# A change to a kernel

A Trainium2 kernel in Tile. Each change is traced through the code before it is run; then its result is given, and at the end why.

## The inputs

From the reference program:

~~~python
D_MODEL = 1024
BATCH = 1
SEQ = 256
DEPTH = 2
HG_HEADS = 4
HG_DK = 128
HG_DV = 128
HG_WIDTH = HG_HEADS * HG_DV
HG_CHUNK = 64
DA_HEADS = 4
DA_HEAD_DIM = 64
DA_V_DIM = 2 * DA_HEAD_DIM
DA_WIDTH = DA_HEADS * DA_V_DIM
Q_BLOCK = 128
D_FF = 2816
N_EXPERTS = 8
TOP_K = 2
D_FF_EXPERT = 3584
N_DENSE = (DEPTH + 1) // 2
N_MOE = DEPTH // 2
ADA_CHUNKS = 6
EPS = 1e-6
IN_SIZES = (HG_HEADS * HG_DK, HG_HEADS * HG_DK, HG_WIDTH, HG_WIDTH,
            DA_HEADS * 2 * DA_HEAD_DIM, DA_HEADS * 2 * DA_HEAD_DIM, DA_WIDTH,
            D_MODEL, D_MODEL)
D_IN = sum(IN_SIZES)
kernel_name = "hybrid_hgrn2_diffattn_moe_adaln"
_drawn_inputs = setup_inputs
def setup_inputs(seed: int = 0) -> dict:
    key = jax.random.key(seed)
    ks = jax.random.split(key, 24)
    f32 = jnp.float32
    D = D_MODEL
    def nrm(k, shape, scale):
        return jax.random.normal(k, shape, f32) * scale
    def gain(k, shape):
        return 1.0 + 0.05 * jax.random.normal(k, shape, f32)
    return {
        "x": nrm(ks[0], (BATCH, SEQ, D), 1.0),
        "c": nrm(ks[1], (BATCH, D), 1.0),
        "ada_w": nrm(ks[2], (DEPTH, D, ADA_CHUNKS * D), 0.5 * D ** -0.5),
        "ada_b": nrm(ks[3], (DEPTH, ADA_CHUNKS * D), 0.02),
        "norm_mix_g": gain(ks[4], (DEPTH, D)),
        "norm_ffn_g": gain(ks[5], (DEPTH, D)),
        "w_in": nrm(ks[6], (DEPTH, D, D_IN), D ** -0.5),
        "hgrn_lb_logits": nrm(ks[7], (DEPTH, HG_HEADS * HG_DK), 0.5),
        "hgrn_norm_g": gain(ks[8], (DEPTH, HG_DV)),
        "da_qnorm_g": gain(ks[9], (DEPTH, DA_HEAD_DIM)),
        "da_knorm_g": gain(ks[10], (DEPTH, DA_HEAD_DIM)),
        "da_lambda": nrm(ks[11], (DEPTH, 4, DA_HEAD_DIM), 0.1),
        "da_subln_g": gain(ks[12], (DEPTH, DA_V_DIM)),
        "w_branch_a": nrm(ks[13], (DEPTH, HG_WIDTH, D), HG_WIDTH ** -0.5),
        "w_branch_b": nrm(ks[14], (DEPTH, DA_WIDTH, D), DA_WIDTH ** -0.5),
        "w_out": nrm(ks[15], (DEPTH, D, D), D ** -0.5),
        "ffn_w1": nrm(ks[16], (N_DENSE, D, D_FF), D ** -0.5),
        "ffn_w3": nrm(ks[17], (N_DENSE, D, D_FF), D ** -0.5),
        "ffn_w2": nrm(ks[18], (N_DENSE, D_FF, D), D_FF ** -0.5),
        "moe_router": nrm(ks[19], (N_MOE, D, N_EXPERTS), D ** -0.5),
        "moe_w1": nrm(ks[20], (N_MOE, N_EXPERTS, D, D_FF_EXPERT), D ** -0.5),
        "moe_w3": nrm(ks[21], (N_MOE, N_EXPERTS, D, D_FF_EXPERT), D ** -0.5),
        "moe_w2": nrm(ks[22], (N_MOE, N_EXPERTS, D_FF_EXPERT, D), D_FF_EXPERT ** -0.5),
    }
def setup_inputs(seed=0):
    import zlib
    import numpy as np
    out = dict(_drawn_inputs(seed))
    spreads = {}
    factors = {'hgrn_norm_g': 4.492,
     'da_qnorm_g': 5.262,
     'da_knorm_g': 4.406,
     'da_lambda': 2.669,
     'da_subln_g': 4.607}
    for name, (base, spread) in spreads.items():
        noise = np.random.default_rng([zlib.crc32(name.encode()), seed]).standard_normal(out[name].shape)
        drawn = base * np.exp(spread * noise) if base else spread * noise
        out[name] = __import__('jax').numpy.asarray(drawn.astype(out[name].dtype))
    for name, factor in factors.items():
        out[name] = (out[name] * factor).astype(out[name].dtype)
    return out
~~~

## The kernel

This version passes the check below. Parts that the changes do not touch are left out, as marked.

~~~python
import math
from contextlib import ExitStack, contextmanager, nullcontext
import concourse.bass as bass
import concourse.tile as tile
from concourse import mybir
from concourse._compat import with_exitstack
F32 = mybir.dt.float32
F32R = mybir.dt.float32r
U8 = mybir.dt.uint8
U32 = mybir.dt.uint32
I32 = mybir.dt.int32
AF = mybir.ActivationFunctionType
ALU = mybir.AluOpType
AX = mybir.AxisListType
P = 128
D = 1024
S = 256
NT = S // P
KD = D // P
DEPTH = 2
HEADS = 4
HD = 64
DFF = 2816
DFE = 3584
NE = 8
EPS = 1e-6
LEVELS = (1, 2, 4, 8, 16, 32, 64)
# ... lines 28 to 34 stand in the diff
ORDER = ("rfsiqktgvao3b012", "rfgqktsvai2ob103")
ADA = {(0, 0): "tttttttt", (0, 1): "vvvvtvvv", (0, 2): "vvvtvvvv", (1, 0): "vvvvvvvv", (1, 1): "vvvvvvvv", (1, 2): "vtvvvvvv"}
QUEUES = (((0, 1), (0, 2)), ((1, 0), (1, 1)), ((1, 2),), ())
RATES = (1, 3, 3, 1)
DELAYS = (2, 8, 4, 0)
SLOTS = {"mix": {"r": 7, "a": 6}, "ffn": {"r": 12}}
@with_exitstack
def hybrid_trunk(ctx: ExitStack, tc: tile.TileContext, x, c, ada_w, ada_b, norm_mix_g, norm_ffn_g, w_in, lb_logits,
                 hgrn_norm_g, qnorm_g, knorm_g, da_lambda, subln_g, w_branch_a, w_branch_b, w_out, ffn_w1, ffn_w3,
                 ffn_w2, moe_router, moe_w1, moe_w3, moe_w2, k_ident, k_alibi, k_levels, k_upper, k_iota,
                 out, upto=99):
    nc = tc.nc
    v_, s_, g_, t_ = nc.vector, nc.scalar, nc.gpsimd, nc.tensor
    PSUM = bass.MemoryType.PSUM
    const = ctx.enter_context(tc.tile_pool(name="const", bufs=1))
    keep = ctx.enter_context(tc.tile_pool(name="keep", bufs=2))
    hp = ctx.enter_context(tc.tile_pool(name="hp", bufs=4))
    gp = ctx.enter_context(tc.tile_pool(name="gp", bufs=4))
    rawp = ctx.enter_context(tc.tile_pool(name="rawp", bufs=RAW_BUFS))
    splp = ctx.enter_context(tc.tile_pool(name="splp", bufs=SPLIT_BUFS))
# ... lines 55 to 61 left out
    def nm(s):
        uid[0] += 1
        return f"{s}_{uid[0]}"
    def w4(name, dt=F32, tag="r"):
        if tag == "h":
            return hp.tile([P, 1024], dt, tag="h", name=nm(name))
        if tag == "g":
            return gp.tile([P, 4 * (S + 2)], dt, tag="g", name=nm(name))[:, :1024]
        return phase[0].tile([P, 1024], dt, tag=tag, name=nm(name), bufs=SLOTS[phase[1]][tag])
    turn_mm = [0]
    def mm():
        turn_mm[0] += 1
        if turn_mm[0] % 3 == 0 and turn_mm[0] > 0:
            return adp.tile([P, 512], F32, tag="mm3", name=nm("mm"))
        return mmp.tile([P, 512], F32, tag="mm", name=nm("mm"))
    def ms():
        return msp.tile([P, 512], F32, tag="ms", name=nm("ms"))
    phase = [None, None]
    def at():
        return atp.tile([P, 512], F32, tag="at", name=nm("at"))
    def small(shape, name, dt=F32, bufs=None, pool=None):
        return (pool or phase[0]).tile(shape, dt, tag=name, name=nm(name), **({"bufs": bufs} if bufs else {}))
    @contextmanager
    def new_phase(name):
        with tc.tile_pool(name=nm(name), bufs=2) as pool:
            phase[:] = [pool, name]
            yield
# ... lines 89 to 91 left out
    def load(src, raw=None, **dims):
        if raw is None:
            raw = rawp.tile([P, 2048], F32, tag="raw", name=nm("raw"))
        if dims:
            n = src.shape[1] * src.shape[2]
            ins = nc.sync.dma_start(raw[:, :n].rearrange("p (k f) -> p k f", **dims), src)
            first_load.append(ins.ins)
        else:
            nc.sync.dma_start(raw, src)
        return raw
# ... lines 102 to 105 left out
    def split(r):
        dims = list(r.shape[1:])
        n = 1
        for d in dims:
            n *= d
        wh = splp.tile([P, 1024], F32R, tag="wh", name=nm("wh"))[:, :n]
        wl = splp.tile([P, 1024], F32R, tag="wl", name=nm("wl"))[:, :n]
        if len(dims) == 2:
            wh, wl = (q.rearrange("p (a b) -> p a b", a=dims[0]) for q in (wh, wl))
        for op, pieces in zip("ad", PIECES[phase[1]]):
            for i in range(pieces):
                c = slice(i * r.shape[1] // pieces, (i + 1) * r.shape[1] // pieces)
                if op == "a":
                    s_.activation(wh[:, c], r[:, c], AF.Copy)
                else:
                    v_.tensor_tensor(wl[:, c], r[:, c], wh[:, c].bitcast(F32), op=ALU.subtract)
        return wh, wl
    def cols_src(w, k0, c0, nk, ncols):
        return w[k0 * P:(k0 + nk) * P, c0:c0 + ncols].rearrange("(k p) f -> p k f", p=P)
    def three(ps, xh, xl, wh, wl, first, last, x_is_moving):
        for i, (a, b) in enumerate(((xh, wh), (xh, wl), (xl, wh))):
            lhs, rhs = (b, a) if x_is_moving else (a, b)
            t_.matmul(ps, lhsT=lhs, rhs=rhs, start=first and i == 0, stop=last and i == 2)
    xT = [const.tile([P, 4, S], F32, name=f"xT{h}") for h in range(2)]
    ident = const.tile([P, P], F32, name="ident")
# ... lines 131 to 143 left out
    for r0, src in ((R_QN, qnorm_g), (R_KN, knorm_g)):
        for half in range(2):
# ... lines 146 to 156 left out
    def ada_steps(l, r):
        got = {}
        wv = ada_w[l].rearrange("(p k) f -> k p f", k=KD)[:, :, r * 2048:(r + 1) * 2048]
        bias = bcol[:, l * 48 + r * 16:l * 48 + r * 16 + 16].rearrange("p (q j) -> p q j", j=4)
        halves = 2 if (l, r) == (0, 0) else 1
        w = 512 // halves
        def step(k):
            if k == 0:
                got["ps"] = [adp.tile([P, 512], F32, tag="ada", name=nm("ada"))] + [at() for _ in range(halves - 1)]
# ... lines 166 to 169 left out
            if k == KD - 1 and halves == 2:
                raw = rawp.tile([P, 2048], F32, tag="raw", name=nm("raw"))
# ... lines 172 to 174 left out
            else:
                raw = load(wv[k])
# ... lines 177 to 186 left out
            for h, acc in enumerate(got["ps"]):
# ... lines 188 to 190 left out
                if k == KD - 1:
                    row, ps = got["row"], ms()
                    v_.tensor_copy(row[:, h * w:(h + 1) * w], acc[:, :w])
                    js = range(h * 4 // halves, (h + 1) * 4 // halves)
                    for i, j in enumerate(js):
                        t_.transpose(ps[:, i * P:(i + 1) * P], row[:, j * P:(j + 1) * P], ident)
                    js = slice(js[0], js[-1] + 1)
# ... lines 198 to 233 left out
    def norm_T(rb, gain, sc, sh, xr=None):
        gm = small([P, KD], "gm", pool=keep)
        hs, ls = ([w4(n, F32R, "h").rearrange("p (k t) -> p k t", k=4) for _ in range(2)] for n in ("hh", "hl"))
        for part in ((0, 1), (2, 3)) if xr else ((0, 1, 2, 3),):
            js = slice(part[0], part[-1] + 1)
            gv, scv, av = (q.rearrange("p (h i) -> p h i", i=4)[:, :, js] for q in (gm, sc, gain))
            v_.scalar_tensor_tensor(gv, scv, 1.0, av, op0=ALU.add, op1=ALU.mult)
            for k in [4 * h + i for h in range(2) for i in part]:
                h, i = k // 4, k % 4
                hi, lo = hs[h], ls[h]
# ... lines 244 to 255 left out
    def proj_T(w, c0, xh, xl, nk, evac, ncols, order=None):
        cw, n_ = 512 if nk == 4 else 256, xh[0].shape[2]
        for b0 in range(0, ncols, cw):
            ps = {}
            for k0 in range(0, nk, 8):
                kn = min(8, nk - k0)
                raw = load(cols_src(w, k0, c0 + b0, kn, cw), k=kn)[:, :kn * cw].rearrange("p (k f) -> p k f", k=kn)
                fill()
                uw = cw // 2
                for u in range(2):
                    wh, wl = split(raw[:, :, u * uw:(u + 1) * uw])
                    for g in range(uw // P):
# ... lines 268 to 270 left out
                        for n, k in enumerate(order or range(kn)):
                            kk = k0 + k
# ... lines 273 to 276 left out
    def proj_N(w, c0, xh, xl, evac):
        ps = [mm() for _ in range(NT)]
        for k0 in range(0, KD, 4):
            raw = load(cols_src(w, k0, c0, 4, 512), k=4)
            fill()
            for h in range(2):
                wh, wl = split(raw[:, h * 1024:(h + 1) * 1024])
                for t in range(NT):
                    tok = slice(t * P, (t + 1) * P)
                    for k in range(2):
                        kk = k0 + 2 * h + k
# ... lines 288 to 337 left out
    v_.tensor_tensor(lmx, lb0, lb1, op=ALU.max)
# ... lines 339 to 357 left out
        hi = heads(w4("oh", F32R, tag))
        lo = heads(w4("ol", F32R, tag))
# ... lines 360 to 377 left out
    def mixer(l, norm, early, rb):
# ... lines 379 to 384 left out
        def parts(early_too=False):
# ... lines 386 to 448 left out
        def scores():
# ... lines 450 to 459 left out
            used = 0
            for li, H in enumerate(LEVELS):
# ... lines 462 to 464 left out
                first, second = pairs(kq, H)[:, :, 0, :], pairs(q, H)[:, :, 1, :]
# ... lines 466 to 502 left out
        def attention(bq):
# ... lines 504 to 507 left out
            nk = (bq + 1) * P
            po = ms()
            for hp in range(HEADS // 2):
                pr = small([P, 2, 2, S], "pr")
                for cc in range(2):
                    ps = at().rearrange("p (h s) -> p h s", h=2)[:, :, :nk]
                    rows_ = slice(cc * HD, (cc + 1) * HD)
# ... lines 515 to 529 left out
                for i in range(2):
# ... lines 531 to 534 left out
                    pt = at()
# ... lines 536 to 557 left out
        yh, yl = [], []
        for i in range(2):
            a, bb = gates[0][i], gates[1][i]
            hi, lo = heads(w4("yh", F32R, "h")), heads(w4("yl", F32R, "h"))
# ... lines 562 to 573 left out
    def unnormed(gain, sc, sh):
        gm = small([P, KD], "gmu", pool=keep, bufs=1)
        v_.scalar_tensor_tensor(gm, sc, 1.0, gain, op0=ALU.add, op1=ALU.mult)
        hs, ls = ([gp.tile([P, 4 * (S + 2)], F32R, tag="g", name=nm(n)).rearrange("p (k t) -> p k t", k=4) for _ in range(2)]
                  for n in ("xh", "xl"))
        for h in range(2):
            hi, lo, b = hs[h][:, :, S:], ls[h][:, :, S:], sh[:, 4 * h:4 * h + 4].unsqueeze(2).broadcast_to((P, 4, 2))
            s_.activation(hi, b, AF.Copy)
            v_.tensor_tensor(lo, b, hi.bitcast(F32), op=ALU.subtract)
        def then(g, xk):
            hi, lo = (q[g // 4][:, g % 4, :S] for q in (hs, ls))
# ... lines 585 to 600 left out
    def dense_ffn(early, rb, norm, l):
        scaled = scaler(rb)
        hh, hl = [], []
        for g0 in range(0, DFF // P, 2):
# ... lines 605 to 610 left out
            sa = small([P, 2, S], "sa")
            hi, lo = (q[-1][:, g0 % 4:g0 % 4 + 2, :] for q in (hh, hl))
            def ev_s(g, ps, sa=sa):
                z, b = scaled(ps)
                s_.activation(sa[:, g, :], z, AF.Silu, bias=b)
            proj_T(ffn_w1[0], g0 * P, xh, xl, KD, ev_s, 256)
            def ev_u(g, ps, sa=sa, hi=hi, lo=lo):
                if ps.shape[1] > S:
                    z, b = scaled(ps)
                    v_.scalar_tensor_tensor(sa[:, g, :], z, b, sa[:, g, :], op0=ALU.add, op1=ALU.mult)
                else:
                    v_.tensor_tensor(sa[:, g, :], sa[:, g, :], ps, op=ALU.mult)
                s_.activation(hi[:, g, :], sa[:, g, :], AF.Copy)
                v_.tensor_tensor(lo[:, g, :], sa[:, g, :], hi[:, g, :].bitcast(F32), op=ALU.subtract)
            proj_T(ffn_w3[0], g0 * P, xh, xl, KD, ev_u, 256)
# ... lines 626 to 632 left out
    def natural(t, j, ps):
        for k in range(4):
            t_.transpose(ps[:, k * P:(k + 1) * P], xT[j][:, k, t * P:(t + 1) * P], ident)
    def store(xs):
        for t in range(NT):
            nc.sync.dma_start(out[0, t * P:(t + 1) * P, :], xs[t])
    def moe(y, l, pdp):
        gain, sc, sh = pcol[:, R_FFN + 8 * l:R_FFN + 8 * l + 8], ada[l, 2]["col"][:, 0:8], ada[l, 1]["col"][:, 8:16]
        gm = small([P, KD], "gm", pool=keep)
        v_.scalar_tensor_tensor(gm, sc, 1.0, gain, op0=ALU.add, op1=ALU.mult)
        rg = small([P, KD, NE], "rg", bufs=1)
        v_.tensor_tensor(rg, router, gm.unsqueeze(2).broadcast_to((P, KD, NE)), op=ALU.mult)
        rsh = small([P, KD, NE], "rsh", bufs=1)
        v_.tensor_tensor(rsh, router, sh.unsqueeze(2).broadcast_to((P, KD, NE)), op=ALU.mult)
        rsum = small([P, NE], "rsum", bufs=1)
        v_.tensor_reduce(rsum, rsh.rearrange("p k e -> p e k"), axis=AX.X, op=ALU.add)
        ps = at()
        t_.matmul(ps[:, :NE], lhsT=ones, rhs=rsum, start=True, stop=True)
        rc = small([P, NE], "rc", bufs=1)
        v_.tensor_copy(rc, ps[:, :NE])
        row = small([P, 512], "sa")
        nc.sync.dma_start(row, ada_b[l, 4096:].rearrange("(q f) -> q f", q=4).unsqueeze(1).broadcast_to((4, 32, 512)))
        v_.tensor_tensor(row, row, ada[l, 2]["row"], op=ALU.add)
        grow = small([P, 512], "sa")[:2 * 32, :]
        nc.sync.dma_start(grow, norm_ffn_g[l].rearrange("(q f) -> q f", q=2).unsqueeze(1).broadcast_to((2, 32, 512)))
        v_.scalar_tensor_tensor(grow, row[:2 * 32, :], 1.0, grow, op0=ALU.add, op1=ALU.mult)
        gmb = to_bcast(grow, 0, w4("gmb", tag="g"))
        g2b = to_bcast(row, 2, small([P, D], "g2b", bufs=1))
        lp = [ms() for _ in range(NT)]
        xs = [small([P, D], "xs") for _ in range(NT)]
        xg = [small([P, D], "xg") for _ in range(NT)]
        def turn(j):
            fs = slice(j * 512, (j + 1) * 512)
            for t in range(NT):
                ps = mm() if j else at()
                natural(t, j, ps)
                s_.activation(xs[t][:, fs], ps, AF.Copy)
                v_.tensor_tensor(xg[t][:, fs], ps, gmb[:, fs], op=ALU.mult)
        acc, ev_x = residual_T(lambda: ada[l, 1]["col"][:, 0:8])
        def ev_r(g, ps):
            ev_x(g, ps)
            for t in range(NT):
                t_.matmul(lp[t][:, :NE], lhsT=xT[g // 4][:, g % 4, t * P:(t + 1) * P], rhs=rg[:, g, :],
                          start=g == 0, stop=g == KD - 1)
            if g == 3:
                turn(0)
        proj_T(w_out[l], 0, y[0], y[1], KD, ev_r, D)
        if SW == 0:
            turn(1)
        r = rows_rstd(acc, lp[0][:, NE:NE + NT])
        if SW == 1:
            turn(1)
        lg = small([P, NT, NE], "lg", bufs=1)
        m8 = small([P, NT, NE], "m8", bufs=1)
        i8 = small([P, NT, NE], "i8", U32, bufs=1)
        for t in range(NT):
            v_.scalar_tensor_tensor(lg[:, t, :], lp[t][:, :NE], r[:, t:t + 1], rc, op0=ALU.mult, op1=ALU.add)
            v_.max(m8[:, t, :], lg[:, t, :])
            v_.max_index(i8[:, t, :], m8[:, t, :], lg[:, t, :])
        if SW == 2:
            turn(1)
        fi = small([P, NT, 2], "fi", bufs=1)
        v_.tensor_scalar(fi, i8[:, :, 0:2], 1.0, None, op0=ALU.add)
        oh = small([P, NT * 2, NE], "oh", bufs=1)
        v_.tensor_tensor(oh, iota[:, :NE].unsqueeze(1).broadcast_to((P, NT * 2, NE)),
                         fi.rearrange("p t i -> p (t i)").unsqueeze(2).broadcast_to((P, NT * 2, NE)), op=ALU.is_equal)
        ohv = oh.rearrange("p (t i) e -> p t i e", i=2)
        mask = small([P, NT, NE], "mask", bufs=1)
        v_.tensor_tensor(mask, ohv[:, :, 0, :], ohv[:, :, 1, :], op=ALU.add)
        ps, count = at(), mm()
        maskv = mask.rearrange("p t e -> p (t e)")
        t_.matmul(ps[:, 0:16], lhsT=upper, rhs=maskv, start=True, stop=False)
        t_.matmul(ps[:, 8:16], lhsT=ones, rhs=mask[:, 0, :], start=False, stop=True)
        t_.matmul(count[:, :16], lhsT=ones, rhs=maskv, start=True, stop=True)
        if SW == 3:
            turn(1)
        posm = small([P, NT, NE], "posm", bufs=1)
# ... lines 710 to 718 stand in the diff
        s_.activation(dl, dl, AF.Exp)
        v_.tensor_scalar(wt[:, :, 0:1], dl, 1.0, None, op0=ALU.add)
        v_.reciprocal(wt[:, :, 0:1], wt[:, :, 0:1])
        v_.tensor_tensor(wt[:, :, 1:2], wt[:, :, 0:1], dl, op=ALU.mult)
        v_.tensor_tensor(oh, oh, wt.rearrange("p t i -> p (t i)").unsqueeze(2).broadcast_to((P, NT * 2, NE)), op=ALU.mult)
        comb = small([P, NT, NE], "comb", bufs=1)
# ... lines 725 to 936 stand in the diff
    def late_constants():
        nc.sync.dma_start(upper, k_upper)
        nc.sync.dma_start(iota, k_iota)
        nc.sync.dma_start(router, moe_router[0].rearrange("(k p) e -> p k e", p=P))
    lams = []
    def lambdas():
        lamv = w4("lamv")
        nc.sync.dma_start(lamv[:, :DEPTH * 4 * HD], da_lambda.rearrange("l f d -> (l f d)").partition_broadcast(P))
        lprod = w4("lprod")[:, :2 * DEPTH * HD].rearrange("p (n d) -> p n d", d=HD)
        lv = lamv[:, :DEPTH * 4 * HD].rearrange("p (n b d) -> p n b d", b=2, d=HD)
        v_.tensor_tensor(lprod, lv[:, :, 0, :], lv[:, :, 1, :], op=ALU.mult)
        lsum = const.tile([P, 2 * DEPTH], F32, name="lsum")
        v_.tensor_reduce(lsum, lprod, axis=AX.X, op=ALU.add)
        lexp = const.tile([P, 2 * DEPTH], F32, name="lexp")
        s_.activation(lexp, lsum, AF.Exp)
        for l in range(DEPTH):
            lam = const.tile([P, 1], F32, name=f"lam{l}")
            v_.tensor_tensor(lam, lexp[:, 2 * l:2 * l + 1], lexp[:, 2 * l + 1:2 * l + 2], op=ALU.subtract)
            v_.tensor_scalar(lam, lam, 0.8 - 0.6 * math.exp(-0.3 * l), None, op0=ALU.add)
            lams.append(lam)
# ... lines 957 to 960 left out
    for l in range(DEPTH):
        if upto <= 2 * l:
            break
        if l == 0:
            fillers.append(lambdas)
# ... lines 966 to 975 left out
        def end_of_mixer(then=None):
            acc, ev_x = residual_T(lambda: ada[l, 1]["col"][:, 0:8], then)
            proj_T(w_out[l], 0, y[0], y[1], KD, ev_x, D)
# ... lines 979 to 982 left out
        if l % 2 == 0:
            with new_phase("ffn"):
                gain = pcol[:, R_FFN + 8 * l:R_FFN + 8 * l + 8]
                sc, sh = ada[l, 2]["col"][:, 0:8], ada[l, 1]["col"][:, 8:16]
                early, then = unnormed(gain, sc, sh)
                acc = end_of_mixer(then)
                queue(*QUEUES[2 * l + 1])
                if l == 0:
                    fillers.append(late_constants)
                filling[:] = -DELAYS[2 * l + 1], RATES[2 * l + 1]
                rb = in_sbuf(norm_rows(acc))
                acc, early = dense_ffn(early, rb, lambda: norm_T(rb, gain, sc, sh), l)
                while fillers:
                    fillers.pop(0)()
        else:
            before_experts.close()
            turn_mm[0] = -(1 << 30)
            with tc.tile_pool(name="pdp", bufs=2, space=PSUM) as pdp, new_phase("moe"):
                moe(y, l, pdp)
    if upto < 4:
        before_experts.close()
        with new_phase("moe"):
            xs = []
            for t in range(NT):
                xs.append(small([P, D], "xs"))
                for j in range(2):
                    ps = at()
                    natural(t, j, ps)
                    s_.activation(xs[t][:, j * 512:(j + 1) * 512], ps, AF.Copy)
            store(xs)
_INS = ["x", "c", "ada_w", "ada_b", "norm_mix_g", "norm_ffn_g", "w_in", "hgrn_lb_logits", "hgrn_norm_g", "da_qnorm_g",
        "da_knorm_g", "da_lambda", "da_subln_g", "w_branch_a", "w_branch_b", "w_out", "ffn_w1", "ffn_w3", "ffn_w2",
        "moe_router", "moe_w1", "moe_w3", "moe_w2"]
_OUTS = [((1, S, D), "float32")]
def _constants():
# ... lines 1018 to 1020 left out
    dist = (i[:, None] + P - np.arange(S)[None, :]).astype(np.float32)
    alibi = np.where(dist[:, None, :] >= 0, -slopes[None, :, None] * dist[:, None, :], np.float32(-1e30))
    s, t = i[:, None], i[None, :]
    levels = np.stack([((t > s) & ((s ^ t) >= h) & ((s ^ t) < 2 * h)).reshape(P, -1, 2, h)[:, :, 1, :].reshape(P, HD)
                       for h in LEVELS], axis=1)
# ... lines 1026 to 1032 left out
def kernel(**inputs):
# ... lines 1034 to 1039 left out
    for name, a in given:
        a = _np.ascontiguousarray(a)
        arrays[f"in_{name}_dram"] = a
        args.append(nc.dram_tensor(f"in_{name}_dram", a.shape, mybir.dt.from_np(a.dtype), kind="ExternalInput").ap())
    for i, (shape, dtype) in enumerate(_OUTS):
        args.append(nc.dram_tensor(f"out_{i}_dram", shape, mybir.dt.from_np(_np.dtype(dtype)), kind="ExternalOutput").ap())
# ... lines 1046 to 1049 left out
~~~

## The check

Each version is built for the chip and then run in the instruction-level simulator with its race detector on. The run must end, and the outputs must be finite and agree with the reference within bounds. A version can fail by a data race, a semaphore race, a deadlock, NaN or inf, wrong values, a read of memory that it has not written, or a refusal by the build. The simulator fills memory that was never written with NaN and refuses most reads of bytes that still belong to an earlier tile. Tile gives a tile its slot at its first write; tiles of one tag take their slots in the order in which the code first writes them, while other ready work may be reordered; a deadlock over slots is found when the kernel is built.

## Change 1, to the kernel above

~~~diff
--- before.py
+++ after.py
@@ -28,7 +28,10 @@
 C_HQ, C_HF, C_HI, C_HG, C_DQ, C_DK, C_DV, C_GA, C_GB = 0, 512, 1024, 1536, 2048, 2560, 3072, 3584, 4608
 R_MIX, R_FFN, R_LB, R_QN, R_KN, R_SUB, R_HN, R_ALL = 0, 16, 32, 40, 42, 44, 46, 48
 RAW_BUFS, RAW_MORE, SPLIT_BUFS, MM_BUFS, MS_BUFS = 6, 6, 4, 2, 2
-OV_AT = 3
+OV_AT = (1, 0)
+CAP, CAP_LOW, NBIG = 96, 64, 3
+CAPS = (96, 64, 96, 64, 96, 64, 96, 64)
+RANK = (None, 3, 0, 4, 1, 5, 2, 6)
 EARLY = 3
 SW = 3
 PIECES = {"mix": (1, 1), "ffn": (1, 1), "moe": (1, 1)}
@@ -710,9 +713,6 @@
         v_.scalar_tensor_tensor(posm.rearrange("p t e -> p (t e)"), ps[:, :16], 1.0, maskv, op0=ALU.add, op1=ALU.mult)
         cnt = small([P, NE], "cnt", bufs=1)
         v_.tensor_reduce(cnt, count[:, :16].rearrange("p (t e) -> p e t", t=NT), axis=AX.X, op=ALU.add)
-        v_.tensor_reduce(cnt[:, 0:1], cnt, axis=AX.X, op=ALU.max)
-        cnti = small([P, 1], "cnti", I32, bufs=1)
-        v_.tensor_copy(cnti, cnt[:, 0:1])
         wt = small([P, NT, 2], "wt", bufs=1)
         dl = small([P, NT, 1], "dl", bufs=1)
         v_.tensor_tensor(dl, m8[:, :, 1:2], m8[:, :, 0:1], op=ALU.subtract)
@@ -725,212 +725,292 @@
         v_.tensor_tensor(comb, ohv[:, :, 0, :], ohv[:, :, 1, :], op=ALU.add)
         def own():
             return small([P, S], "sqk", pool=keep).rearrange("p (t s) -> p t s", t=NT)
-        def slots(e, pos, weight, pm=None):
+        def slots(pos, weight, n=P, pm=None):
             pm = small([P, NT, P], "pm") if pm is None else pm
             for t in range(NT):
-                w = weight[:, t:t + 1] if weight is r else weight[:, t, e:e + 1]
-                v_.tensor_scalar(pm[:, t, :], iota, pos[:, t, e:e + 1], w, op0=ALU.is_equal, op1=ALU.mult)
+                v_.tensor_scalar(pm[:, t, :n], iota[:, :n], pos[:, t:t + 1], weight[:, t:t + 1], op0=ALU.is_equal, op1=ALU.mult)
             return pm
-        def pick(ps, j, pm):
+        def pick(ps, j, pm, n):
             for k in range(4):
                 kk = j * 4 + k
                 for t in range(NT):
-                    t_.matmul(ps[:, k * P:(k + 1) * P], lhsT=xg[t][:, kk * P:(kk + 1) * P], rhs=pm[:, t, :],
+                    t_.matmul(ps[:, k * n:(k + 1) * n], lhsT=xg[t][:, kk * P:(kk + 1) * P], rhs=pm[:, t, :n],
                               start=t == 0, stop=t == NT - 1)
-        def way_back(e, pos, own=lambda: None):
-            pm, pt = slots(e, pos, comb, own()), own()
+        def gather(p):
+            n = CAPS[p]
+            pm = slots(pos_of[p], r, n)
+            xp = gp.tile([P, KD * CAP], F32, tag="g", name=nm("X"))[:, :KD * n].rearrange("p (k n) -> p k n", n=n)
+            for j in range(2):
+                ps = ms()[:, :4 * n]
+                pick(ps, j, pm, n)
+                js = slice(j * 4, j * 4 + 4)
+                v_.tensor_tensor(xp[:, js, :], ps.rearrange("p (k n) -> p k n", n=n),
+                                 sh[:, js].unsqueeze(2).broadcast_to((P, 4, n)), op=ALU.add)
+            return xp
+        first_x = None
+        pos_of, comb_of, ids = [posm[:, :, 0]], [comb[:, :, 0]], [None]
+        first_x = gather(0)
+        NR = NE - 1
+        key = small([P, NE], "key", bufs=1)
+        v_.scalar_tensor_tensor(key, cnt, 8.0, iota[:, :NE], op0=ALU.mult, op1=ALU.subtract)
+        gt = small([P, NR, NR], "gt", bufs=1)
+        v_.tensor_tensor(gt, key[:, 1:].unsqueeze(1).broadcast_to((P, NR, NR)), key[:, 1:].unsqueeze(2).broadcast_to((P, NR, NR)),
+                         op=ALU.is_gt)
+        rank = small([P, NR], "rank", bufs=1)
+        v_.tensor_reduce(rank, gt, axis=AX.X, op=ALU.add)
+        v_.tensor_scalar(rank, rank, 1.0, None, op0=ALU.add)
+        sel = small([P, NR, NR], "sel", bufs=1)
+        v_.tensor_tensor(sel, iota[:, :NR].unsqueeze(2).broadcast_to((P, NR, NR)), rank.unsqueeze(1).broadcast_to((P, NR, NR)),
+                         op=ALU.is_equal)
+        by = small([P, NR, NR], "by", bufs=1)
+        def ranked(src, name):
+            n = src.shape[1]
+            dst = small([P, n, NR], name, bufs=1)
+            for i in range(n):
+                v_.tensor_tensor(by, sel, src[:, i, 1:].unsqueeze(1).broadcast_to((P, NR, NR)), op=ALU.mult)
+                v_.tensor_reduce(dst[:, i, :], by, axis=AX.X, op=ALU.add)
+            return dst
+        number = ranked(iota[:, :NE].unsqueeze(1), "number")
+        idi = small([P, NR], "idi", I32, bufs=1)
+        v_.tensor_scalar(idi, number[:, 0, :], -1.0, None, op0=ALU.add)
+        posr = ranked(posm, "posr")
+        combr = ranked(comb, "combr")
+        for p in range(1, NE):
+            pos_of.append(posr[:, :, RANK[p]])
+            comb_of.append(combr[:, :, RANK[p]])
+        cap = small([P, NE], "cap", bufs=1)
+        v_.memset(cap[:, 0:1], float(CAPS[0]))
+        v_.tensor_scalar(cap[:, 1:], rank, NBIG + 0.5, float(CAP - CAP_LOW), op0=ALU.is_lt, op1=ALU.mult)
+        v_.tensor_scalar(cap[:, 1:], cap[:, 1:], float(CAP_LOW), None, op0=ALU.add)
+        over = small([P, NE], "over", bufs=1)
+        v_.tensor_tensor(over, cnt, cap, op=ALU.subtract)
+        most = small([P, 1], "most", bufs=1)
+        v_.tensor_reduce(most, over, axis=AX.X, op=ALU.max)
+        cnti = small([P, 1], "cnti", I32, bufs=1)
+        v_.tensor_scalar(cnti, most, float(S), None, op0=ALU.add)
+        ups = [mm(), mm(), at()]
+        dns = [pdp.tile([P, 512], F32, tag="pd", name=nm("pd")) for _ in range(2)]
+        def overflow():
+            pos2 = small([P, NT, NE], "pos2", bufs=1)
+            v_.tensor_tensor(pos2, posm, cap.unsqueeze(1).broadcast_to((P, NT, NE)), op=ALU.subtract)
+            for turn_ in range(2):
+                for e in range(NE):
+                    overflow_of(e, pos2)
+                v_.tensor_scalar(pos2, pos2, -128.0, None, op0=ALU.add)
+        def overflow_of(e, pos2):
+            pm = slots(pos2[:, :, e], r, P, own())
+            xo = [small([P, 512], "row", pool=keep, bufs=1)] + [small([P, S], "sumsq", pool=keep) for _ in range(2)]
+            xo = [q[:, i:i + P] for q in xo for i in range(0, q.shape[1], P)]
+            for j in range(2):
+                ps = ms()
+                pick(ps, j, pm, P)
+                for k in range(4):
+                    kk = j * 4 + k
+                    s_.activation(xo[kk], ps[:, k * P:(k + 1) * P], AF.Identity, bias=sh[:, kk:kk + 1])
+            pm, pt = slots(pos2[:, :, e], comb[:, :, e], P, own()), own()
             ps = ms()
             for t in range(NT):
                 t_.transpose(ps[:, t * P:(t + 1) * P], pm[:, t, :], ident)
-            pt = small([P, NT, P], "pt", bufs=1) if pt is None else pt
             s_.activation(pt.rearrange("p t s -> p (t s)"), ps[:, :S], AF.Copy)
-            return pt
-        def way_parted(e):
-            pt = way_back(e, posm)
-            weight = small([P, 1], "weight", bufs=1)
-            v_.tensor_reduce(weight, pt.rearrange("p t s -> p (t s)"), axis=AX.X, op=ALU.add)
-            one = small([P, NT, P], "one", F32R, bufs=1)
-            v_.tensor_scalar(one, pt, 0.0, None, op0=ALU.not_equal)
-            return one, weight
-        def overflow():
-            pos2 = small([P, NT, NE], "pos2", bufs=1)
-            v_.tensor_scalar(pos2, posm, -128.0, None, op0=ALU.add)
-            for e in range(NE):
-                pm = slots(e, pos2, r, own())
-                xo = [small([P, 512], "row", pool=keep, bufs=1)] + [small([P, S], "sumsq", pool=keep) for _ in range(2)]
-                xo = [q[:, i:i + P] for q in xo for i in range(0, q.shape[1], P)]
-                for j in range(2):
+            pab, pd = ups[:2], dns
+            for ch in range(DFE // 512):
+                for wm, pa in zip((moe_w1, moe_w3), pab):
+                    for k in range(KD):
+                        rw = small([P, 512], "sa")
+                        nc.sync.dma_start(rw, wm[0, e, k * P:(k + 1) * P, ch * 512:(ch + 1) * 512])
+                        t_.matmul(pa, lhsT=xo[k], rhs=rw, start=k == 0, stop=k == KD - 1)
+                sa = small([P, 512], "sa")
+                s_.activation(sa, pab[0], AF.Silu)
+                v_.tensor_tensor(sa, sa, pab[1], op=ALU.mult)
+                ps = ms()
+                for k in range(4):
+                    t_.transpose(ps[:, k * P:(k + 1) * P], sa[:, k * P:(k + 1) * P], ident)
+                uT = small([P, 512], "sa")
+                s_.activation(uT, ps, AF.Copy)
+                for k in range(4):
+                    kk = ch * 4 + k
+                    for h in range(2):
+                        rw = small([P, 512], "sa")
+                        nc.sync.dma_start(rw, moe_w2[0, e, kk * P:(kk + 1) * P, h * 512:(h + 1) * 512])
+                        t_.matmul(pd[h], lhsT=uT[:, k * P:(k + 1) * P], rhs=rw, start=kk == 0, stop=kk == DFE // P - 1)
+            for h in range(2):
+                fs = slice(h * 512, (h + 1) * 512)
+                sa = small([P, 512], "sa")
+                v_.tensor_tensor(sa, pd[h], g2b[:, fs], op=ALU.mult)
+                for t in range(NT):
                     ps = ms()
-                    pick(ps, j, pm)
-                    for k in range(4):
-                        kk = j * 4 + k
-                        s_.activation(xo[kk], ps[:, k * P:(k + 1) * P], AF.Identity, bias=sh[:, kk:kk + 1])
-                pt = way_back(e, pos2, own)
-                pd = [at() for _ in range(2)]
-                for ch in range(DFE // 512):
-                    pab = [mm() for _ in range(2)]
-                    for wm, pa in zip((moe_w1, moe_w3), pab):
-                        for k in range(KD):
-                            rw = small([P, 512], "sa")
-                            nc.sync.dma_start(rw, wm[0, e, k * P:(k + 1) * P, ch * 512:(ch + 1) * 512])
-                            t_.matmul(pa, lhsT=xo[k], rhs=rw, start=k == 0, stop=k == KD - 1)
-                    sa = small([P, 512], "sa")
-                    s_.activation(sa, pab[0], AF.Silu)
-                    v_.tensor_tensor(sa, sa, pab[1], op=ALU.mult)
-                    ps = ms()
-                    for k in range(4):
-                        t_.transpose(ps[:, k * P:(k + 1) * P], sa[:, k * P:(k + 1) * P], ident)
-                    uT = small([P, 512], "sa")
-                    s_.activation(uT, ps, AF.Copy)
-                    for k in range(4):
-                        kk = ch * 4 + k
-                        for h in range(2):
-                            rw = small([P, 512], "sa")
-                            nc.sync.dma_start(rw, moe_w2[0, e, kk * P:(kk + 1) * P, h * 512:(h + 1) * 512])
-                            t_.matmul(pd[h], lhsT=uT[:, k * P:(k + 1) * P], rhs=rw, start=kk == 0, stop=kk == DFE // P - 1)
+                    t_.matmul(ps, lhsT=pt[:, t, :], rhs=sa, start=True, stop=True)
+                    v_.tensor_tensor(xs[t][:, fs], xs[t][:, fs], ps, op=ALU.add)
+        units = [(p, i) for p in range(NE) for i in range(4)]
+        def half_of(i):
+            return 512 if i < 3 else 256
+        def up_srcs(p, i):
+            n, c0 = half_of(i), i * 1024
+            nk = 1024 // n
+            for k0 in range(0, KD, nk):
+                for wm in (moe_w1, moe_w3):
+                    yield lambda wm=wm, k0=k0: wm[0, which(p)].rearrange("o (k p) f -> p (o k) f", p=P)[:, k0:k0 + nk, c0:c0 + 2 * n]
+        def down_srcs(p, i):
+            n = half_of(i)
+            rows_ = n // P
+            for k0 in range(0, rows_, 2):
                 for h in range(2):
-                    fs = slice(h * 512, (h + 1) * 512)
-                    sa = small([P, 512], "sa")
-                    v_.tensor_tensor(sa, pd[h], g2b[:, fs], op=ALU.mult)
-                    for t in range(NT):
-                        ps = ms()
-                        t_.matmul(ps, lhsT=pt[:, t, :], rhs=sa, start=True, stop=True)
-                        v_.tensor_tensor(xs[t][:, fs], xs[t][:, fs], ps, op=ALU.add)
-        units = [(e, ch) for e in range(NE) for ch in range(DFE // 512)]
+                    c = i * 1024 // n + h
+                    yield lambda c=c, k0=k0: moe_w2[0, which(p)].rearrange("o (c p k) f -> p (o c) k f", p=P, k=rows_)[:, c, k0:k0 + 2, :]
+        def which(p):
+            if p == 0:
+                return slice(0, 1)
+            if ids[p] is None:
+                ids[p] = nc.values_load(idi[0:1, RANK[p]:RANK[p] + 1], engines=(mybir.EngineType.SP,), min_val=1, max_val=NE - 1)
+            return bass.ds(ids[p], 1)
+        ids += [None] * NR
         plan = []
-        def down_src(e, ch, k0):
-            return moe_w2[0, e, (ch * 4 + k0) * P:(ch * 4 + k0 + 2) * P, :].rearrange("(k p) f -> p k f", p=P), 2
-        for n, (e, ch) in enumerate(units):
-            plan += [(cols_src(wm[0, e], k0, ch * 512, 4, 512), 4) for wm in (moe_w1, moe_w3) for k0 in (0, 4)]
+        for n, unit in enumerate(units):
+            plan += up_srcs(*unit)
             if n:
-                plan += [down_src(*units[n - 1], k0) for k0 in (0, 2)]
-        e, ch = units[-1]
-        plan += [(cols_src(moe_w2[0, e], ch * 4, 0, 4, 512), 4), ([cols_src(moe_w2[0, e], ch * 4, c, 4, 256) for c in (512, 768)], 4)]
+                plan += down_srcs(*units[n - 1])
+        plan += down_srcs(*units[-1])
         loaded = []
-        slots_ = RAW_BUFS + RAW_MORE + 1
+        slots_ = RAW_BUFS + RAW_MORE + 1 + SPLIT_BUFS
         def ahead(n):
             while len(loaded) < min(n, len(plan)):
-                (src, k), turn_ = plan[len(loaded)], len(loaded) % slots_
-                if turn_ == slots_ - 1:
-                    raw, halves = None, [xt.rearrange("p k t -> p (k t)") for xt in xT]
+                src, turn_ = plan[len(loaded)](), len(loaded) % slots_
+                k = src.shape[1]
+                if turn_ >= RAW_BUFS + RAW_MORE:
+                    if turn_ == RAW_BUFS + RAW_MORE:
+                        halves = [xt.rearrange("p k t -> p (k t)") for xt in xT]
+                    else:
+                        halves = [splp.tile([P, 1024], F32, tag=tag, name=nm("raw")) for tag in ("wh", "wl")]
+                    for h, half in enumerate(halves):
+                        nc.sync.dma_start(half.rearrange("p (k f) -> p k f", k=k // 2), src[:, h * k // 2:(h + 1) * k // 2, :])
                 else:
                     tag = {"pool": phase[0], "tag": "raw2", "bufs": RAW_MORE} if turn_ >= RAW_BUFS else {"pool": rawp, "tag": "raw"}
                     raw = tag.pop("pool").tile([P, 2048], F32, name=nm("raw"), **tag)
                     halves = [raw[:, h * 1024:(h + 1) * 1024] for h in range(2)]
-                if raw is None and not isinstance(src, list):
-                    k //= 2
-                    src = [src[:, h * k:(h + 1) * k, :] for h in range(2)]
-                if isinstance(src, list):
-                    for half, part in zip(halves, src):
-                        nc.sync.dma_start(half.rearrange("p (k f) -> p k f", k=k), part)
-                else:
                     load(src, raw, k=k)
                 loaded.append(halves)
         used = [0]
-        def next_halves():
+        def next_tile():
             ahead(used[0] + 1)
             used[0] += 1
-            return [split(half) for half in loaded[used[0] - 1]]
+            return loaded[used[0] - 1]
         ahead(slots_)
-        def gather(e):
-            pm = slots(e, posm, r)
-            hi, lo = (w4("g", F32R, "g") for _ in range(2))
-            for j in range(2):
-                ps = at()
-                pick(ps, j, pm)
-                for k in range(4):
-                    kk = j * 4 + k
-                    ks, src = slice(kk * P, (kk + 1) * P), ps[:, k * P:(k + 1) * P]
-                    s_.activation(hi[:, ks], src, AF.Identity, bias=sh[:, kk:kk + 1])
-                    v_.scalar_tensor_tensor(lo[:, ks], src, sh[:, kk:kk + 1], hi[:, ks].bitcast(F32),
-                                            op0=ALU.add, op1=ALU.subtract)
-            return hi, lo
-        def up(gh, gl):
-            pab = []
-            for _ in range(2):
-                pa = mm()
-                for k0 in (0, 4):
-                    for h, (wh, wl) in enumerate(next_halves()):
-                        for k in range(2):
-                            kk = k0 + 2 * h + k
-                            ks, fs = slice(kk * P, (kk + 1) * P), slice(k * 512, (k + 1) * 512)
-                            three(pa, gh[:, ks], gl[:, ks], wh[:, fs], wl[:, fs], kk == 0, kk == KD - 1, False)
-                pab.append(pa)
+        def up(p, i, xp):
+            n, rows_, big = half_of(i), half_of(i) // P, CAPS[p] > 64
+            nk = 1024 // n
+            for k0 in range(0, KD, nk):
+                tiles = [next_tile() for _ in range(2)]
+                for k in range(k0, k0 + nk):
+                    at_ = (k - k0) * 2 * n
+                    rhs = [[tiles[m][at_ // 1024][:, at_ % 1024 + h * n:at_ % 1024 + (h + 1) * n] for h in range(2)] for m in range(2)]
+                    for m in range(2):
+                        for h in range(2):
+                            for s in range(2):
+                                q = 32 * (2 * h + s)
+                                t_.matmul(ups[m][q:q + 32, :n], lhsT=xp[:, k, 32 * s:32 * s + 32], rhs=rhs[m][h], start=k == 0, stop=k == KD - 1)
+                    if big:
+                        for m in range(2):
+                            for h in range(2):
+                                q = 32 * (2 * m + h)
+                                t_.matmul(ups[2][q:q + 32, :n], lhsT=xp[:, k, 64:96], rhs=rhs[m][h], start=k == 0, stop=k == KD - 1)
             sa = small([P, 512], "sa")
-            s_.activation(sa, pab[0], AF.Silu)
-            v_.tensor_tensor(sa, sa, pab[1], op=ALU.mult)
-            ps = ms()
-            for k in range(4):
-                t_.transpose(ps[:, k * P:(k + 1) * P], sa[:, k * P:(k + 1) * P], ident)
-            u = w4("u", F32R, "h")
-            s_.activation(u[:, :512], ps, AF.Copy)
-            v_.tensor_tensor(u[:, 512:], ps, u[:, :512].bitcast(F32), op=ALU.subtract)
-            return u
-        def down(ch, u, pd):
-            for k0 in (0, 2):
-                for k, (wh, wl) in enumerate(next_halves()):
-                    add_rows(ch, u, k0 + k, [(ps, wh[:, fs], wl[:, fs]) for ps, fs in pd])
-        def add_rows(ch, u, k, parts):
-            us, ul = (slice(o + k * P, o + (k + 1) * P) for o in (0, 512))
-            for ps, wh, wl in parts:
-                three(ps, u[:, us], u[:, ul], wh, wl, ch == 0 and k == 0, ch == DFE // 512 - 1 and k == 3, False)
-        def scatter(way, ps, fs, last, parted=True):
-            n = fs.stop - fs.start
+            s_.activation(sa[:, :n], ups[0][:, :n], AF.Silu)
+            v_.tensor_tensor(sa[:, :n], sa[:, :n], ups[1][:, :n], op=ALU.mult)
+            parts = [(sa, 0, P)]
+            if big:
+                sb = small([P, 512], "sa")
+                s_.activation(sb[64:, :n], ups[2][:64, :n], AF.Silu)
+                v_.tensor_tensor(sb[64:, :n], sb[64:, :n], ups[2][64:, :n], op=ALU.mult)
+                parts.append((sb, 64, 64))
+            def turned():
+                u = w4("u", tag="h")
+                us = []
+                for i_, (q, p0, m) in enumerate(parts):
+                    ps = ms()[:, :rows_ * m]
+                    for k in range(rows_):
+                        t_.transpose(ps[:, k * m:(k + 1) * m], q[p0:, :n].rearrange("s (p k) -> s k p", k=rows_)[:, k, :], ident[p0:, p0:])
+                    dst = u[:, 512 * i_:512 * i_ + rows_ * m]
+                    (v_.tensor_copy(dst, ps) if i_ else s_.activation(dst, ps, AF.Copy))
+                    us.append(dst.rearrange("p (k m) -> p k m", m=m))
+                return us
+            return turned
+        def down(p, i, us):
+            rows_ = half_of(i) // P
+            for k0 in range(0, rows_, 2):
+                tiles = [next_tile() for _ in range(2)]
+                for k in range(k0, k0 + 2):
+                    first, last = i == 0 and k == 0, i == 3 and k == rows_ - 1
+                    rhs = [[tiles[h][k - k0][:, c * 512:(c + 1) * 512] for c in range(2)] for h in range(2)]
+                    for h in range(2):
+                        for c in range(2):
+                            for s in range(2):
+                                q = 32 * (2 * c + s)
+                                t_.matmul(dns[0][q:q + 32, :], lhsT=us[0][:, k, 64 * h + 32 * s:64 * h + 32 * s + 32], rhs=rhs[h][c],
+                                          start=first and h == 0, stop=last and h == 1)
+                    if len(us) > 1:
+                        for c in range(2):
+                            for h in range(2):
+                                q = 32 * (2 * c + h)
+                                t_.matmul(dns[1][q:q + 32, :], lhsT=us[1][:, k, 32 * h:32 * h + 32], rhs=rhs[h][c], start=first, stop=last)
+        def way_back(p):
+            nb = 2 if CAPS[p] > 64 else 1
+            ps = ms()[:, :nb * S]
+            for b in range(nb):
+                pm = small([P, NT, P], "pm")
+                io = iota[:, 64 * b:64 * b + (32 if b else 64)]
+                n = io.shape[1]
+                for t in range(NT):
+                    v_.tensor_scalar(pm[:, t, :].rearrange("p (d n) -> p d n", n=n), io.unsqueeze(1).broadcast_to((P, P // n, n)),
+                                     pos_of[p][:, t:t + 1], comb_of[p][:, t:t + 1], op0=ALU.is_equal, op1=ALU.mult)
+                    t_.transpose(ps[:, b * S + t * P:b * S + (t + 1) * P], pm[:, t, :], ident)
+            weight = small([P, 2], "weight")
+            v_.tensor_reduce(weight[:, :nb], ps.rearrange("p (b t) -> p b t", b=nb), axis=AX.X, op=ALU.add)
+            one = w4("one", F32R, "g")[:, :2 * S].rearrange("p (b t s) -> p b t s", b=2, t=NT)
+            v_.tensor_scalar(one[:, :nb].rearrange("p b t s -> p (b t s)"), ps, 0.0, None, op0=ALU.not_equal)
+            return one, weight
+        def finish(p, way):
             one, weight = way
-            ya = small([P, 512], "sa")[:, :n]
-            v_.scalar_tensor_tensor(ya, ps, weight, g2b[:, fs], op0=ALU.mult, op1=ALU.mult)
-            if parted:
+            ys = []
+            for b in range(2 if CAPS[p] > 64 else 1):
+                ya = small([P, 512], "sa")
+                for c in range(2):
+                    cs_ = slice(64 * c, 64 * c + 64)
+                    v_.scalar_tensor_tensor(ya[cs_], dns[b][cs_], weight[cs_, b:b + 1], g2b[cs_, c * 512:(c + 1) * 512], op0=ALU.mult, op1=ALU.mult)
                 y = w4("y", F32R, "h")
-                yh, yl = y[:, :n], y[:, 512:512 + n]
-                s_.activation(yh, ya, AF.Copy)
-                v_.tensor_tensor(yl, ya, yh.bitcast(F32), op=ALU.subtract)
+                s_.activation(y[:, :512], ya, AF.Copy)
+                v_.tensor_tensor(y[:, 512:], ya, y[:, :512].bitcast(F32), op=ALU.subtract)
+                ys += [(b, y[:, :512]), (b, y[:, 512:])]
             for t in range(NT):
-                ps = ms()[:, :n]
-                if parted:
-                    t_.matmul(ps, lhsT=one[:, t, :], rhs=yh, start=True, stop=False)
-                    t_.matmul(ps, lhsT=one[:, t, :], rhs=yl, start=False, stop=True)
-                else:
-                    t_.matmul(ps, lhsT=one[:, t, :].bitcast(F32), rhs=ya, start=True, stop=True)
-                v_.tensor_tensor(xs[t][:, fs], xs[t][:, fs], ps, op=ALU.add)
-                if last:
-                    nc.sync.dma_start(out[0, t * P:(t + 1) * P, fs], xs[t][:, fs])
-        def finish(e, ch, u, pd):
-            if (e, ch) != units[-1]:
-                down(ch, u, pd)
-                if ch == DFE // 512 - 1:
-                    for ps, fs in pd:
-                        scatter(way[0], ps, fs, False)
-                return
-            for k0, (wh, wl) in zip((0, 2), next_halves()):
-                for k in range(2):
-                    ws = slice(k * 512, (k + 1) * 512)
-                    add_rows(ch, u, k0 + k, [(pd[0][0], wh[:, ws], wl[:, ws])])
-            scatter(way[0], *pd[0], True)
-            for part, (wh, wl) in zip(pd[1:], next_halves()):
-                for k in range(4):
-                    ws = slice(k * 256, (k + 1) * 256)
-                    add_rows(ch, u, k, [(part[0], wh[:, ws], wl[:, ws])])
-                scatter(way[0], *part, True, part is not pd[-1])
-        parts, before, way = gather(0), None, [None]
-        for n, (e, ch) in enumerate(units):
-            if ch == 0:
-                here = parts
-                pd = [(pdp.tile([P, 512], F32, tag="pd", name=nm("pd")), slice(c, c + 512)) for c in (0, 512)]
-                if e == NE - 1:
-                    pd[1:] = [(ps[:, :256], slice(c, c + 256)) for ps, c in ((pd[1][0], 512), (at(), 768))]
-            u = up(*here)
+                ps = [ms() for _ in range(2)]
+                for n, (b, y) in enumerate(ys):
+                    for c in range(2):
+                        cs_ = slice(64 * c, 64 * c + 64)
+                        t_.matmul(ps[c], lhsT=one[cs_, b, t, :], rhs=y[cs_, :], start=n == 0, stop=n == len(ys) - 1)
+                for c in range(2):
+                    fs = slice(c * 512, (c + 1) * 512)
+                    v_.tensor_tensor(xs[t][:, fs], xs[t][:, fs], ps[c], op=ALU.add)
+                    if p == NE - 1:
+                        nc.sync.dma_start(out[0, t * P:(t + 1) * P, fs], xs[t][:, fs])
+        here, before, way = first_x, None, {}
+        for n, (p, i) in enumerate(units):
+            turned = up(p, i, here)
             if before:
-                finish(*before)
-            before = (e, ch, u, pd)
-            if n == OV_AT:
-                flag = nc.values_load(cnti[0:1, 0:1], min_val=0, max_val=S)
-                with tc.If(flag > P):
+                down(*before)
+                if before[1] == 3:
+                    finish(before[0], way[before[0]])
+            before = (p, i, turned())
+            if (p, i) == OV_AT:
+                flag = nc.values_load(cnti[0:1, 0:1], min_val=0, max_val=2 * S)
+                with tc.If(flag > S):
                     overflow()
-            if ch == 2:
-                way[0] = way_parted(e)
-            if ch == 4 and e + 1 < NE:
-                parts = gather(e + 1)
-        finish(*before)
+            if i == 1:
+                way[p] = way_back(p)
+            if i == 2 and p + 1 < NE:
+                here_next = gather(p + 1)
+            if i == 3 and p + 1 < NE:
+                here = here_next
+        down(*before)
+        finish(before[0], way[before[0]])
     upper = const.tile([P, P], F32, name="upper")
     iota = const.tile([P, P], F32, name="iota")
     router = const.tile([P, KD, NE], F32, name="router")
~~~

### Trace

1. Hunks in order.
- Constants: `OV_AT = (1, 0)`, new `CAP`, `CAPS`, `RANK`, `NBIG`.
- `cnti` no longer comes from the maximum of `cnt`.
- `slots`, `pick` and `gather` take a width `n`. `xp` is an F32 tile of tag "g", with PSUM from `ms()`.
- New ranking tiles `key`, `gt`, `rank`, `sel`, `by`, `idi`, `posr`, `combr`, `cap`.
- `ups = [mm(), mm(), at()]` and `dns` (two "pd" banks) are allocated once. `overflow_of` reuses them inside `tc.If`.
- Weight sources become register-indexed (`bass.ds`). `slots_` gains "wh"/"wl" tiles.
- `up` and `down` use column-tiled fp32 matmuls of 32 partitions. `way_back` and `finish` are rewritten.

2. Gather. For p=0, n=96: `ms()[:, :384]` fits one bank. `xp` has 768 columns, under the tag's `4 * (S + 2)`. The groups per k in `pick` run t=0,1 one after another on disjoint columns, so no start clears an open group. Tag "g" has 4 slots. It holds `gmb` (dead after `turn(1)`), `xp`, `one`, the next `xp` and the next `one`, at most four live.

3. Ranking. `fi = i8 + 1` is compared with `iota[:, :NE]`, so iota counts from 1. `key = 8*cnt - iota` is distinct per expert. `rank` runs 1..7 and `sel[a, e]` marks rank a+1. `number - 1` gives ids 1..7, inside `min_val=1, max_val=7`. `RANK` maps p=2,4,6 to ranks 0,1,2, where `CAPS` is 96. `cap` gives 96 for `rank < 3.5`. The two agree.

4. Plan against use. For i<3: n=512, nk=2, eight up sources of `[P,2,1024]` and four down sources. For i=3: n=256, nk=4, c0=3072, columns to 3584, four up sources and two down sources. `up` takes 2 tiles per k0 and `down` takes 2 per k0, in the plan's order: up(n), then down(n-1). `slots_` = 6+6+1+4 = 17, and one k0 step holds two tiles, so nothing starves. In `down_srcs`, i=3 gives c = 12+h with chunks of 256 rows, so rows 3072 and 3328 onward. These match `u`, whose column `p*rows_+k` comes from `"s (p k) -> s k p"`.

5. `up` matmuls. Output `ups[m][q:q+32]` with q = 0, 32, 64, 96 gives one group per quadrant. The Trainium skill, "PSUM — Partial Sum Buffer", states that a first matmul clears bits only in the quadrants it writes, so the four groups are independent. In `down`, `dns[0]` quadrant (c,s) starts at `first and h == 0` and continues over h=1, which sums both halves correctly. `dns[1]` keeps h on separate quadrants, and `way_back` duplicates the 32 slots by `broadcast_to((P, P // n, n))`, so `finish` sums them in its contraction.

6. Big part. `s_.activation(sb[64:, :n], ups[2][:64, :n], AF.Silu)` reads PSUM from partition 0 and writes SBUF from partition 64. The Trainium skill does not say whether ScalarE may shift partitions this way, so this stays an open build risk. The multiply has one PSUM input, both inputs starting at 64. The transposes use `q[64:]` and `ident[64:, 64:]`, row position 64. All of them write one `ms()` bank from the same row tile. `sb[:64]` is never read.

7. Does the program reach the overflow branch? The router logit has a token part and a constant part `rc` from the shift. `sh` has a spread near 0.5 × the rms of the conditioning, about 0.3, against token logits of spread about 1. The mean count is 64. The low-ranked four of experts 1..7 need at most 64 each. The fourth largest of seven, the median, lies near 64 or a little below, so it can exceed 64. Whether `flag > S` fires cannot be settled from the code. Both paths need checking.

8. The branch position. `OV_AT = (1, 0)` is n=4. Before it come `up(1,0)`, `down(0,3)`, `finish(0)` and `before = (1, 0, turned())`. `turned()` has already copied `sa` into `u`, so `ups` is free. `dns` is finished for expert 0 and not yet started for expert 1. Overwriting both inside the branch harms nothing, because `up` restarts at `k == 0` and `down` restarts with `first`. The `ups` and `dns` tiles are long-lived, so the branch needs only "ms", "sa" and the keep tags. The 2 slots of "sqk" hold the first `pm`, then the second `pm` and `pt`; the first `pm` is dead after `pick`. With `pos2 = posm - cap`, unrouted tokens go negative and match no iota value. Two turns cover 256 more slots.

9. "sa" slots (2). In `up`, `sa` and `sb` stay live until `turned()`, which is called only after `down(*before)` and `finish`:
`turned = up(p, i, here)`, then `finish(before[0], ...)`, then `turned()`.
- n=4: unit (1,0) is not big, so `sa` holds one slot. `finish(0)` has nb=2, with `ya` for b=0 and then b=1. Each `ya` is released after its split into `y`, so they share the second slot in turn, and this closes.
- n=8: unit (2,0) is big, `CAPS[2] = 96`. `sa` and `sb` take both slots. `before` is (1,3), so `finish(1)` runs and asks `ya = small([P, 512], "sa")`. This third tile waits for `sa` to be released.

10. Is that wait a cycle? `sa` is released after the transposes in `turned()`, which come later in the code but may be reordered. They need an "ms" slot: `ps = ms()[:, :rows_ * m]`. Tiles of one tag are first written in code order. `finish(1)` writes `ps = [ms() for _ in range(2)]` for t=0 and t=1 before `turned()` writes its `ps`. Those matmuls read `y`, which is made from `ya`. The chain runs as follows: `ya` needs a "sa" slot, the slot needs the transposes, the transposes need their "ms" tile, that tile follows finish's "ms" tiles, and those need `y` and so `ya`. The release of `sb` goes through the same `turned()`.

11. The slot count of "sa". `new_phase` opens the pool with `bufs=2`. Every printed `small([P, 512], "sa")` in `moe` passes no `bufs`, and `small` then adds none. The earlier `row` and `grow` are dead by then. Tag "h" shows the same order: `y` comes before `u`. The cycle recurs at n=16 and n=24. The old `up` did its transposes at once, so `sa` never lived across a finish.

12. Space: the new small tiles are a few hundred bytes each, and the total cannot be formed from the printed lines. PSUM tags gain no new banks.

13. Weighing. The "sa" cycle at unit (2,0) does not depend on data or schedule, and a slot deadlock is found at build. The partition shift in step 6 is a possible refusal at tracing, which would come earlier, but no stated rule makes it certain. The forecast is a deadlock found when the kernel is built.

Verdict before the run: it deadlocks (chance of passing: 6 in 100).

### Result

The version deadlocked.

~~~text
DeadlockException: Deadlock detected!
Tile pm_4664_19322 (needed by I-19323, InstTensorScalarPtr from kernel.py::731) is waiting for a slot of tag 'pm' of pool 'moe_1085' (bufs=2); all of that tag's slots are held by pm_4643_19119, pm_4644_19124.
Tile sa_4613_18888 (needed by I-18889, InstTensorScalarPtr from kernel.py::978) is waiting for a slot of tag 'sa' of pool 'moe_1085' (bufs=2); all of that tag's slots are held by sa_4609_18862, sa_4610_18865.
Tile raw_4670_19350 (needed by I-19352, InstDMACopy from kernel.py::885) is waiting for a slot of tag 'wh' of pool 'splp' (bufs=4); all of that tag's slots are held by raw_4633_19045, raw_4635_19049, raw_4659_19281, raw_4668_19346.
If the tiles on a line above must be live at the same time, raise bufs= for their tag or give some of them another tag.
  line 1126, in kernel: with tile.TileContext(nc, schedule_with_timeline_sim=True) as tc:
~~~

## Trying a fix

Steps 9 to 11 found it: `sa_4609` and `sa_4610` match `sa` and `sb` of unit (2,0), and `sa_4613` is the `ya` of `finish(1)`. The repair leaves one "sa" slot for `ya`; `sb` moves to tag "h", which needs no new space.

~~~diff
--- before.py
+++ after.py
@@ -919,5 +919,5 @@
             parts = [(sa, 0, P)]
             if big:
-                sb = small([P, 512], "sa")
+                sb = w4("sb", tag="h")[:, :512]
                 s_.activation(sb[64:, :n], ups[2][:64, :n], AF.Silu)
                 v_.tensor_tensor(sb[64:, :n], sb[64:, :n], ups[2][64:, :n], op=ALU.mult)
~~~

Only `sa` then crosses `finish`, so `ya` has a slot. Tag "h" has four slots: at unit (2,0) the previous `u`, `sb` and one `y` take three, and the new `u` the fourth. At (2,1) two `u` and `sb` fit. The waits on "pm" and "wh" look like consequences. SBUF does not grow. Remaining risks are faults the deadlock hid: values from the quadrant-tiled groups, the partition shift in `sb`, and the register-indexed loads. Chance of passing: 77 in 100.

The patched version passed the check.

The run bears out the cause: with `sb` in tag "h" the build ends and the check passes, though the patched version was not run on a chip. "pm" and "wh" kept their slots, so those waits were consequences. The patch cures the fault and adds no order that the data do not need, beyond sharing four "h" slots with `u` and `y`. The change stands whole, and the printed code shows no other place to mend.

## Why change 1 failed

The rule that decides is the check's: tiles of one tag are first written in code order. `turned()` therefore cannot take its "ms" tile before the `ps` tiles of `finish`, and those wait for `ya`. In the earlier kernel `up` transposed `sa` at once, so no "sa" tile lived across `scatter`.

On a chip. The build stops while the instructions are being ordered, so no program exists and nothing reaches a chip.

The trace in hindsight. Steps 9 and 10 decided it: `sa` and `sb` fill both "sa" slots at n=8, and the "ms" order closes the cycle. Step 11's `bufs=2` matches the message, and n=16 and n=24 recount correctly.

Two side remarks are inexact. Step 8's list of the branch's tags leaves out `pos2`, which has one slot of its own. Step 12's size is loose: the largest new small tiles, `gt`, `sel` and `by`, are 7 × 7 × 4 = 196 bytes per partition.

Step 3 inferred that iota counts from 1, while `k_iota` is left out. Step 7 rested on estimated logit spreads, and whether `flag > S` fires stays unsettled.

Step 6's partition shift, `sb[64:, :n]` from `ups[2][:64, :n]`, also stands in the patched version, so the build accepts it. Step 12's space doubt closes for that version.

To carry over. When a change defers a tile's last reader past other code, as `turned()` is deferred past `finish`, count the tiles of that tag that stay live across that code, together with those that the code itself needs at once, against `bufs`, on the trip with the most live tiles. If they do not fit, check whether the deferred reader must itself wait for that code, through its data or through a tile of some tag that is first written after the waiting code's tiles.
